# A change to a kernel

A Trainium2 kernel in Tile. Each change is traced through the code before it is run; then its result is given, and at the end why.

## The inputs

From the reference program:

~~~python
D_MODEL = 1024
BATCH = 1
SEQ = 512
DEPTH = 2
N_MIXERS = 3
MEM_LEN = 256
DA_HEADS = 8
DA_HEAD_DIM = 64
DA_QBLOCK = 128
ROPE_THETA = 10000.0
POOL_WINDOWS = (2, 4, 8, 16)
POOL_GROUPS = len(POOL_WINDOWS)
POOL_GROUP_DIM = D_MODEL // POOL_GROUPS
RET_HEADS = 4
RET_QK_DIM = D_MODEL // RET_HEADS
RET_V_DIM = 2 * RET_QK_DIM
RET_CHUNK = 128
XA_HEADS = 4
XA_HEAD_DIM = D_MODEL // XA_HEADS
D_FF = 2816
DEEPNORM_ALPHA = (2 * DEPTH) ** 0.25
DEEPNORM_BETA = (8 * DEPTH) ** -0.25
LN_EPS = 1e-5
N_DA = len(range(0, DEPTH, N_MIXERS))
N_POOL = len(range(1, DEPTH, N_MIXERS))
N_RET = len(range(2, DEPTH, N_MIXERS))
kernel_name = "hybrid_diffattn_pool_retention_deepnorm"
_drawn_inputs = setup_inputs
def setup_inputs(seed: int = 0) -> dict:
    key = jax.random.key(seed)
    ks = jax.random.split(key, 24)
    f32 = jnp.float32
    D, F = D_MODEL, D_FF
    nrm = lambda k, shape, std: jax.random.normal(k, shape, f32) * std
    x = nrm(ks[0], (BATCH, SEQ, D), 1.0)
    mem = nrm(ks[1], (BATCH, MEM_LEN, D), 1.0)
    offset = jax.random.randint(ks[2], (BATCH, 1), 0, 4096, dtype=jnp.int32)
    positions = (jnp.arange(SEQ, dtype=jnp.int32)[None, :] + offset).astype(jnp.int32)
    ffn_w_in = nrm(ks[3], (DEPTH, 2, D, 2 * F), D ** -0.5)
    ffn_w_out = nrm(ks[4], (DEPTH, 2, F, D), F ** -0.5 * DEEPNORM_BETA)
    ln_g = 1.0 + nrm(ks[5], (DEPTH, 4, D), 0.02)
    ln_b = nrm(ks[6], (DEPTH, 4, D), 0.02)
    da_w_qkv = nrm(ks[7], (N_DA, D, 3 * DA_HEADS * 2 * DA_HEAD_DIM), D ** -0.5)
    da_w_o = nrm(ks[8], (N_DA, DA_HEADS * 2 * DA_HEAD_DIM, D),
                 (DA_HEADS * 2 * DA_HEAD_DIM) ** -0.5 * DEEPNORM_BETA)
    da_lam_q = nrm(ks[9], (N_DA, 2, DA_HEAD_DIM), 0.1)
    da_lam_k = nrm(ks[10], (N_DA, 2, DA_HEAD_DIM), 0.1)
    da_subln_g = 1.0 + nrm(ks[11], (N_DA, 2 * DA_HEAD_DIM), 0.02)
    pool_w = nrm(ks[12], (N_POOL, POOL_GROUPS, POOL_GROUP_DIM, POOL_GROUP_DIM),
                 POOL_GROUP_DIM ** -0.5 * DEEPNORM_BETA)
    pool_b = nrm(ks[13], (N_POOL, POOL_GROUPS, POOL_GROUP_DIM), 0.02)
    pool_scale = 1.0 + nrm(ks[14], (N_POOL, D), 0.02)
    ret_w_qkvg = nrm(ks[15], (N_RET, D, 2 * RET_HEADS * RET_QK_DIM + 2 * RET_HEADS * RET_V_DIM),
                     D ** -0.5)
    ret_w_o = nrm(ks[16], (N_RET, RET_HEADS * RET_V_DIM, D),
                  (RET_HEADS * RET_V_DIM) ** -0.5 * DEEPNORM_BETA)
    xa_wq = nrm(ks[17], (DEPTH, D, D), D ** -0.5)
    xa_wkv = nrm(ks[18], (DEPTH, D, 2 * D), D ** -0.5)
    xa_wo = nrm(ks[19], (DEPTH, D, D), D ** -0.5 * DEEPNORM_BETA)
    return {"x": x, "mem": mem, "positions": positions,
            "ffn_w_in": ffn_w_in, "ffn_w_out": ffn_w_out, "ln_g": ln_g, "ln_b": ln_b,
            "da_w_qkv": da_w_qkv, "da_w_o": da_w_o, "da_lam_q": da_lam_q,
            "da_lam_k": da_lam_k, "da_subln_g": da_subln_g,
            "pool_w": pool_w, "pool_b": pool_b, "pool_scale": pool_scale,
            "ret_w_qkvg": ret_w_qkvg, "ret_w_o": ret_w_o,
            "xa_wq": xa_wq, "xa_wkv": xa_wkv, "xa_wo": xa_wo}
def setup_inputs(seed=0):
    import zlib
    import numpy as np
    out = dict(_drawn_inputs(seed))
    spreads = {}
    factors = {'da_lam_q': 8.0, 'da_subln_g': 23.537, 'pool_b': 4.029, 'pool_scale': 25.197}
    for name, (base, spread) in spreads.items():
        noise = np.random.default_rng([zlib.crc32(name.encode()), seed]).standard_normal(out[name].shape)
        drawn = base * np.exp(spread * noise) if base else spread * noise
        out[name] = __import__('jax').numpy.asarray(drawn.astype(out[name].dtype))
    for name, factor in factors.items():
        out[name] = (out[name] * factor).astype(out[name].dtype)
    return out
~~~

## The kernel

This version passes the check below. Parts that the changes do not touch are left out, as marked.

~~~python
import math
from contextlib import ExitStack, contextmanager, nullcontext
import numpy as np
import concourse.bass as bass
import concourse.tile as tile
from concourse import mybir
F32 = mybir.dt.float32
F32R = mybir.dt.float32r
I32 = mybir.dt.int32
AF = mybir.ActivationFunctionType
ALU = mybir.AluOpType
AX = mybir.AxisListType
PSUM = bass.MemoryType.PSUM
P = 128
D = 1024
S = 512
NT = S // P
KC = D // P
DFF = 2816
FC = DFF // P
DEPTH = 2
MEM = 256
ALPHA = (2 * DEPTH) ** 0.25
EPS = 1e-5
DA_H = 8
DA_DK = 64
XA_H = 4
WINDOWS = (2, 4, 8, 16)
LAM_INIT = 0.8 - 0.6 * math.exp(-0.3 * 0)
NEG = -float(2.0**100)
BAND = P + 16
V_FIRST, LEAD, GAP = 6, 6000, 900
W_SC, W_T, W_O, W_E = (1.1, 1.4, 1.8, 2.2), (0.5, 0.7, 0.9, 1.1), (0.4, 0.8, 0.6, 1.1), (0.6, 0.8)
LT, LO, LS = 2, 3, 4
HALVES = (slice(0, DA_DK), slice(DA_DK, P))
FFN_TURNS = (((0, 1, 2), ()), ((3, 4), (0, 1)), ((5, 6), (2, 3)), ((7, 8), (4, 5)), ((9, 10), (6, 7)))
FFN_LAST = (8, 9, 10)
GATES = {"xa": (1, 2)}
LAST = ((0, 0), (0, 1), (1, 0), (1, 1), (0, 2), (1, 2), (0, 3), (1, 3))
TURNS = ((1, 2), (0, 3))
APART, ROUND, LINE = 64, 512, 0
INV_FREQ_BITS = (
# ... lines 43 to 47 left out
def _two_pi_pieces():
    two_pi = 2.0 * math.pi
    pieces, rest = [], two_pi
    for bits in (11, 11, 11):
        e = math.floor(math.log2(abs(rest)))
        unit = 2.0 ** (e - bits + 1)
        c = math.floor(rest / unit) * unit
        pieces.append(c)
        rest -= c
    pieces.append(rest)
    return pieces
# ... lines 59 to 74 left out
WAIT = object()
def drain(units):
    for _ in units:
        pass
class Trunk:
    def __init__(self, tc, a, out, upto=8):
        self.tc, self.nc, self.a, self.out, self.upto = tc, tc.nc, a, out, upto
        self.side, self.late, self.gates = [], [], []
    def split(self, hi, lo, src):
        return (
            self.nc.scalar.copy(hi, src),
            self.nc.vector.tensor_sub(lo, src, hi.bitcast(F32)),
        )
    def split_scaled(self, hi, lo, src, scale):
        self.nc.scalar.activation(hi, src, AF.Copy, scale=scale)
        self.nc.vector.scalar_tensor_tensor(
            lo, src, scale, hi.bitcast(F32), ALU.mult, ALU.subtract
        )
    def act(self, tag, shape=(P, S), dtype=F32R):
        return self.phase[tag].tile(list(shape), dtype, tag=tag, name=tag, bufs=self.bufs[tag])
    def pair(self, tag, shape=(P, S)):
        return self.act(tag, shape), self.act(tag, shape)
    def pool(self, name, **k):
        return self.tc.tile_pool(name=name, bufs=1, reuse_waits="tile", **k)
    def pad(self, ctx, nbytes):
        if nbytes:
            pool = ctx.enter_context(self.pool("pad"))
            pool.tile([P, nbytes // 4], F32, tag="pad", name="pad")
    def to_x(self, ctx):
        self.pad(ctx, ROUND - APART)
    def to_w(self, ctx):
        self.pad(ctx, APART)
    @contextmanager
    def phase_pool(self, gain, spare, **bufs):
        self.gain, self.spare, self.bufs, self.phase = gain, spare, bufs, {}
        with ExitStack() as ctx:
            for t in bufs:
                if t == "_x":
                    self.to_x(ctx)
                else:
                    self.phase[t] = ctx.enter_context(self.pool(t))
            yield
    @contextmanager
    def stage_pools(self, w, raw, order):
        with ExitStack() as ctx:
            self.stage = {}
            for n in order:
                if n == order[0]:
                    self.to_w(ctx)
                if n == "mem":
                    self.to_x(ctx)
                self.stage[n] = ctx.enter_context(self.pool(n))
            self.banks = {n: ctx.enter_context(self.pool(n, space=PSUM)) for n in ("px", "py", "yz")}
            self.w_bufs, self.raw_bufs, self.aux_turn = w, raw, 0
            yield
    def raw_tile(self, shape, tag="raw"):
        return self.stage[tag].tile([P] + list(shape), F32, tag=tag, name=tag, bufs=self.raw_bufs[tag])
    def mm(self, name):
        return self.mmp.tile([P, S], F32, tag="mm", name=name)
    def aux(self, name, tag=None):
        if tag is None:
            tag = list(self.banks)[self.aux_turn % 3]
            self.aux_turn += 1
        return self.banks[tag].tile([P, S], F32, tag=tag, name=name, bufs=2)
    def small(self, tag, shape=(P, 2)):
        return self.smallp.tile(list(shape), F32, tag=tag, name=tag)
    def tmp(self, tag, shape=(P, S)):
        return self.act(tag, shape, F32)
    def mm3(self, out, w, x, start, stop, again=False):
        mm = self.nc.tensor.matmul
        mm(out, w[0], x[0], start=start, stop=False, skip_group_check=again)
        mm(out, w[0], x[1], start=False, stop=False, skip_group_check=again)
        self.last_mm = mm(out, w[1], x[0], start=False, stop=stop, skip_group_check=again)
        return 3 * max(107, out.shape[-1] * 0.42)
    def weave(self, main, side, gap, lead=0):
        self.clock, credit, weight = 0, -lead, 1.0
        for ns in main:
            self.clock += ns
            credit += ns
            while credit >= gap * weight:
                credit -= gap * weight
                weight = next(side, WAIT)
                if weight is WAIT:
                    credit, weight = 0, 1.0
                weight = weight or 1.0
        self.clock = float("inf")
        drain(side)
    def raw(self, shape, src):
        t = self.raw_tile(shape)
        self.nc.sync.dma_start(t, src)
        return t
    def raw_cols(self, w, c0, width=256):
        raw = self.raw_tile((8, 256))
        self.nc.sync.dma_start(
            raw[:, :, :width], w[:, c0 : c0 + width].rearrange("(k p) n -> p k n", p=P)
        )
        return raw
    def split_weights(self, hi, lo, src):
        if not self.gates:
            return self.split(hi, lo, src)
        gate = self.gates.pop(0)
        act, dve = self.turned if gate == NT and not self.late else self.ends[min(gate, NT - 1)]
        with self.tc.issue_after(act.ins):
            first = self.nc.scalar.copy(hi, src)
        with self.tc.issue_after(dve.ins):
            return first, self.nc.vector.tensor_sub(lo, src, hi.bitcast(F32))
    def hl(self, shape):
        return (
            self.stage["wh"].tile(shape, F32R, tag="wh", name="wh", bufs=self.w_bufs),
            self.stage["wl"].tile(shape, F32R, tag="wl", name="wl", bufs=self.w_bufs),
        )
    def load(self, shape, src, homes=None):
        t = homes.pop(0) if homes else self.raw_tile(shape)
        self.nc.sync.dma_start(t, src)
        return t
    def load_cols(self, w, c0, homes=None):
        cols = [w[:, c0 + j * P : c0 + (j + 1) * P] for j in range(2)]
        return [self.load([KC, P], c.rearrange("(k p) n -> p k n", p=P), homes) for c in cols]
    def load_wide(self, w, c0, homes=None):
        rows = [w[j * S : (j + 1) * S, c0 : c0 + 256] for j in range(2)]
        return [self.load([4, 256], r.rearrange("(k p) n -> p k n", p=P), homes) for r in rows]
    def halves(self, raw):
        w = self.hl(list(raw.shape))
        self.weight_splits.append(self.split_weights(w[0], w[1], raw))
        return w
    def halves_wide(self, raws):
        ws = [self.halves(raw) for raw in raws]
        return [(w[0][:, i], w[1][:, i]) for w in ws for i in range(4)]
    def cols(self, raw, j):
        w = self.hl([P, 8, P])
        self.split_weights(w[0], w[1], raw[:, :, j * P : (j + 1) * P])
        return w
    def raw_heads(self, w, c0):
        raw = self.raw_tile((2, KC, P))
        for j in range(2):
            c = c0 + j * P
            self.nc.sync.dma_start(raw[:, j], w[:, c : c + P].rearrange("(k p) n -> p k n", p=P))
        return raw
    def cols_rope(self, raw, j):
        nc = self.nc
        w = self.hl([P, 8, P])
        src = raw[:, j].rearrange("p k (m h q e) -> p (k m) q h e", m=2, h=2, q=2)
        hi, lo = (t.rearrange("p k (m q h e) -> p (k m) q h e", m=2, q=2, h=2) for t in w)
        nc.scalar.copy(hi, src)
        for q in range(2):
            nc.vector.tensor_sub(lo[:, :, q], src[:, :, q], hi[:, :, q].bitcast(F32))
        return w
    def wide(self, raw):
        got = []
        for j in range(0, 8, 4):
            t = self.hl([P, 4, 256])
            self.split_weights(t[0], t[1], raw[:, j : j + 4])
            got += [(t[0][:, i], t[1][:, i]) for i in range(4)]
        return got
    def rows(self, w, k0, kn, c0, homes=None):
        got = []
        for k in range(0, kn, 4):
            n = min(4, kn - k)
            r0 = (k0 + k) * P
            src = lambda j, n: w[r0 + j * P : r0 + (j + n) * P, c0 : c0 + S].rearrange(
                "(k p) n -> p k n", p=P
            )
            if self.raw_bufs["raw"] > 2:
                raws = [self.load([2, S], src(j, 2)) for j in range(0, n, 2)]
            else:
                raw = self.raw_tile((4, S))
                self.nc.sync.dma_start(raw[:, :n], src(0, n))
                raws = [raw[:, j : j + 2] for j in range(0, n, 2)]
            if homes:
                got += [home() for home in homes]
                for j, t in enumerate(got):
                    self.split(t[0], t[1], raws[j // 2][:, j % 2])
# ... lines 247 to 250 left out
    def xs(self, k, t0=0, t1=S):
        h, j = divmod(k, 4)
        return self.xh[h][:, j, t0:t1], self.xl[h][:, j, t0:t1]
    def project(self, out, w, parts=((0, S),)):
        for t0, t1 in parts:
            for k in range(KC):
                yield self.mm3(
                    out[:, t0:t1],
                    (w[0][:, k], w[1][:, k]),
                    self.xs(k, t0, t1),
                    start=k == 0,
                    stop=k == KC - 1,
                )
    def load_row(self, tag, row):
        if self.wide_gain:
            got = [self.tmp(tag, (P, D))]
        else:
            got = [self.tmp(tag) for _ in range(2)]
        n = D // len(got)
        for i, t in enumerate(got):
            src = row[None, i * n : (i + 1) * n]
            self.nc.sync.dma_start(t, src.to_broadcast([P, n]))
        return got
    def begin_ln(self, layer, i, scale):
        self.ln_scale, self.wide_gain = scale, self.gain[0] != "pooled"
        self.ln_gb = [
            self.load_row(tag, self.a[n][layer, i]) for tag, n in zip(self.gain, ("ln_g", "ln_b"))
        ]
        self.ends, self.adds, self.starts = [], {}, []
        self.ln_next = ("pool" if layer else "da", "xa", "ffn", "ffn")[i]
        self.next_gates = GATES.get(self.ln_next, ())
        self.ln_sums = [
            self.smallp.tile([P, 2], F32, tag=f"sums{t}", name="sums", bufs=1) for t in range(NT)
        ]
        self.last_ln = layer * 4 + i + 1 == self.upto
        self.make_xt = not self.last_ln and self.ln_next != "pool"
        if self.make_xt:
            self.new_xt()
    def ln_add(self, t, half, scale, ps):
        X = self.X[t][:, half * S : (half + 1) * S]
        self.adds[half, t] = self.nc.vector.scalar_tensor_tensor(
            X, X, scale, ps, ALU.mult, ALU.add, accum_out=self.ln_sums[t][:, half : half + 1]
        )
    def ln_token(self, t):
# ... lines 295 to 298 left out
        nc.vector.tensor_scalar(mean, s[:, 0:1], s[:, 1:2], -1.0 / D, ALU.add, ALU.mult)
        if self.last_ln or not self.wide_gain:
            cols = [slice(half * S, (half + 1) * S) for half in range(2)]
        else:
            cols = [slice(0, D)]
        if self.wide_gain:
            g, b = ([x[0][:, c] for c in cols] for x in (g, b))
        y = [X[:, c] for c in cols]
        if self.last_ln and t == NT - 1:
            y = [self.tmp(self.spare) for _ in range(2)]
# ... lines 309 to 313 left out
        nc.gpsimd.tensor_tensor(rstd, var, self.mhalf[:, 0:1], ALU.pow)
        for i, c in enumerate(cols):
            begin = nc.vector.scalar_tensor_tensor(y[i], X[:, c], mean, g[i], ALU.add, ALU.mult)
        for i, c in enumerate(cols):
            end = nc.vector.scalar_tensor_tensor(X[:, c], y[i], rstd, b[i], ALU.mult, ALU.add)
            if self.last_ln:
# ... lines 320 to 327 left out
    def summed(self, half, t, scale, ps):
        self.ln_add(t, half, scale, ps)
        if self.late and (half, t) in TURNS:
            self.turn_late(len(self.late) - 1)
        if half:
            self.ln_token(t)
    def turn_late(self, wait=0):
        while self.late[wait:]:
            t = self.late.pop(0)
            for half in range(2):
                self.turn(t, half)
    def new_xt(self):
        self.xh = [self.xtp.tile([P, 4, S], F32R, tag="xh", name="xh") for _ in range(2)]
        self.xl = [self.xtp.tile([P, 4, S], F32R, tag="xl", name="xl") for _ in range(2)]
        self.factors = self.factor_views()
    def turn(self, t, half, two_pass=None):
        pt = self.aux("pt", "px" if "ra" in self.stage else None).rearrange("p (c n) -> p c n", c=4)
        c0 = half * S
        with self.behind() if self.last_mm else nullcontext():
            self.transpose4(pt, [self.X[t][:, c0 + j * P : c0 + (j + 1) * P] for j in range(4)])
        o = slice(t * P, (t + 1) * P)
        if self.ln_next == "ffn":
            hi, lo = self.factors[half]
        else:
            hi, lo = self.xh[half], self.xl[half]
        self.turned = self.split(hi[:, :, o], lo[:, :, o], pt)
    def queue_behind(self, ins, first):
        info = mybir.DependencyInfo(mybir.DependencyClass.NoSync, mybir.DependencyReason.DATA)
        self.tc.add_manual_dep(ins.ins, first.ins.name, info, reason="queue_behind")
    def behind(self):
        return self.tc.issue_after(self.last_mm.ins)
    def transpose4(self, pt, blocks):
        for j, b in enumerate(blocks):
            self.nc.tensor.transpose(pt[:, j], b, self.ident)
    def to_tokens(self, parts, w, k0, kn, first, last, scale, homes=(None, None)):
        nc = self.nc
        ws = [None, None]
        for half, t in LAST if last else sorted(LAST):
            c, o = slice(half * S, (half + 1) * S), slice(t * P, (t + 1) * P)
            if t == 0:
                ws[half] = self.rows(w, k0, kn, half * S, homes[half])
            ps = self.mm("ps")
            for k in range(kn):
                h = parts[k]
                yield self.mm3(ps, (h[0][:, o], h[1][:, o]), ws[half][k], k == 0, k == kn - 1)
            if last:
                self.summed(half, t, scale if first else 1.0, ps)
            else:
                X = self.X[t][:, c]
# ... lines 377 to 379 left out
    def ffn(self, layer, j, ln, beside=None):
        w_in, w_out = self.a["ffn_w_in"][layer, j], self.a["ffn_w_out"][layer, j]
        self.seven_of, self.factors = {}, self.factor_tiles()
        def start(turn):
            ups, down = FFN_TURNS[turn]
            early = (2, 1, 1) if turn == 0 else (0, 0)
            got = [self.up(w_in, u, lane, early[lane]) for lane, u in enumerate(ups)]
            if down:
                got.append(self.down(down, w_out, 2.0 * ALPHA if down[0] == 0 else 1.0))
            for n, g in enumerate(got):
                next(g)
                if turn == n == 0 and self.load_rest:
                    self.load_rest.pop()()
            return got
        works = start(0)
# ... lines 395 to 407 left out
        next(second)
        n = len(FFN_TURNS)
        for turn in range(n):
            behind = turn == n - 1
            for step in range(1 if turn == 0 else 0, 9 if behind else 7):
# ... lines 413 to 418 left out
                if beside and step == turn + 2 == 2:
                    beside()
                for w in works[: None if not behind or step > 1 else -1]:
                    next(w, None)
            works = coming
        drain(works[0])
    def factor_views(self):
        views = [t.rearrange("p a (b n) -> p (a b) n", n=2 * P) for t in self.xh + self.xl]
        got = [v[:, i : i + 4] for v in views for i in (0, 4)]
        return list(zip(got[:4], got[4:]))
    def factor_tiles(self):
        new = lambda: [self.act("xe", (P, 4, 2 * P)) for _ in range(3)]
        return self.factor_views() + list(zip(new(), new()))
    def second_factors(self):
        nc, F, H = self.nc, self.factors, 2 * P
        s1, s2, a21, s3 = (self.tmp(f"b{i}", (P, 4, H)) for i in range(1, 5))
        def part(i, x, o=slice(0, H)):
            self.split(F[i][0][:, :, o], F[i][1][:, :, o], x)
        for t in (2, 3):
            o = slice(t % 2 * P, (t % 2 + 1) * P)
            pts = []
            for half in range(2):
                pt = self.aux("pt", (("py", "yz"), ("px", "py"))[t % 2][half])
                pt = pt.rearrange("p (c n) -> p c n", c=4)
                c0 = half * S
                with self.behind():
                    self.transpose4(pt, [self.X[t][:, c0 + j * P : c0 + (j + 1) * P] for j in range(4)])
                pts.append(pt)
            nc.scalar.copy(a21[:, :, o], pts[0])
# ... lines 448 to 451 left out
        raw = [self.tmp("hb", (P, 4, H)) for _ in range(2)]
# ... lines 453 to 464 left out
    def up(self, w, u, lane, early):
        nc, H = self.nc, 2 * P
        def source(row, col):
            c0 = (col - 1) * DFF + u * H
            return w[(row - 1) * S : row * S, c0 : c0 + H].rearrange("(k p) n -> p k n", p=P)
        def load(tag, *block):
            t = self.raw_tile((4, H), tag)
            nc.sync.dma_start(t, source(*block))
            return t
        def more(t, *block):
            nc.gpsimd.dma_start(t, source(*block), accum_op=ALU.add)
        def operand(raw):
            v = self.hl([P, 4, H])
            splits.append(self.split(v[0], v[1], raw))
            return v
        def product(ps, v, a, start=False):
            x = self.factors[a]
            for j in range(2):
                o = slice(j * P, (j + 1) * P)
                for k in range(4):
                    self.mm3(
                        ps[:, j], (v[0][:, k, o], v[1][:, k, o]), (x[0][:, k], x[1][:, k]),
                        start and j == k == 0, j == 1 and k == 3, True,
                    )
# ... lines 489 to 492 left out
        yz = "py" if third else "yz"
        ra = load("ra", 1, 1)
        rc = load("rc", 2, 1)
        yield
        v = operand(ra)
# ... lines 498 to 510 left out
        y = bank(self.aux("y", yz))
        product(y, v2 or operand(rc), 1, True)
        hr = self.tmp("hr", (P, 2, S))
        h1, h2 = hr[:, :, :H], hr[:, :, H:]
# ... lines 515 to 519 left out
        more(ra, 2, 2)
        rd = load("rc", 2, 2)
        p5 = sp()
        nc.scalar.copy(p5, z)
# ... lines 524 to 562 left out
    def down(self, pairs, w, scale):
        nc = self.nc
        r0 = pairs[0] * 2 * P
        rows = w[r0 : r0 + 4 * P].rearrange("(k c p) n -> p c k n", c=2, p=P)
        def load(i, c, half):
            t = self.tmp(f"b{i}", (P, 2, S))
            nc.sync.dma_start(t, rows[:, c - 1, :, (half - 1) * S : half * S])
            return t
        b11, b21, b12, b22 = load(1, 1, 1), load(2, 2, 1), load(3, 1, 2), load(4, 2, 2)
        yield
        hs = [self.seven_of[u] for u in pairs]
        def operand(raw):
            t = self.hl([P, 2, S])
            self.split(t[0], t[1], raw)
            return [(t[0][:, i], t[1][:, i]) for i in range(2)]
        def more(t, x):
            nc.vector.tensor_tensor(t, t, x, ALU.add)
        def product(ps, b, a, ws, start=False):
            o = slice(b * P, (b + 1) * P)
            for k in range(2):
                h, l = hs[k][a]
                self.mm3(ps, (h[:, o], l[:, o]), ws[k], start and k == 0, k == 1, not start)
        started = set()
        def add(ps, t, half):
            X = self.X[t][:, half * S : (half + 1) * S]
            by = 1.0 if (t, half) in started else scale
            started.add((t, half))
            op = ALU.subtract if half else ALU.add
            nc.vector.scalar_tensor_tensor(X, X, by, ps, ALU.mult, op)
        B = range(2)
# ... lines 593 to 636 left out
    def plain_down(self, w, layer, j, ln):
        tiles = [[self.raw_tile((2, S), t) for t in ("ra", "ra", "rc")]]
        tiles.append([self.tmp(t, (P, 2, S)) for t in ("b4", "b3", "b2")])
        for half in range(2):
            for t, u in zip(tiles[half], FFN_LAST):
                src = w[u * 2 * P : (u + 1) * 2 * P, half * S : (half + 1) * S]
                self.nc.sync.dma_start(t, src.rearrange("(c p) n -> p c n", p=P))
        yield
        if (layer, j) == (1, 0):
# ... lines 646 to 674 left out
    def rope_tables(self):
# ... lines 676 to 680 left out
        V = nc.vector
        V.tensor_copy(ang, pi32)
        V.tensor_scalar(ang, ang, self.rope[:, 0:1], None, ALU.mult)
        M = float(1.5 * 2**23)
        def rounded(dst, src, by):
            V.tensor_scalar(dst, src, float(np.float32(by)), M, ALU.mult, ALU.add)
            V.tensor_scalar(dst, dst, M, None, ALU.subtract)
        def less(m, c):
            V.scalar_tensor_tensor(r, m, -c, r, ALU.mult, ALU.add)
# ... lines 690 to 708 left out
    def lam(self):
# ... lines 710 to 715 left out
        d = self.ropep.tile([P, 2], F32, name="lam_d")
        nc.vector.tensor_reduce(d, lq, AX.X, ALU.add)
        nc.scalar.activation(d, d, AF.Exp)
        n = self.ropep.tile([P, 1], F32, name="nlam")
# ... lines 720 to 722 left out
    def da_values(self, h, vs):
        raw = self.raw_cols(self.a["da_w_qkv"][0], 2 * D + h * P)
        ws = self.wide(raw)
        for t in range(0, NT, 2):
            ps = self.mm("v").rearrange("p (t n) -> p t n", t=2)
            for i in range(2):
                o = (t + i) * P
                for k in range(KC):
                    yield self.mm3(ps[:, i], self.xs(k, o, o + P), ws[k], k == 0, k == KC - 1)
            self.turn_late()
            v = self.act("v", (P, 2, 2, 2, P))
# ... lines 734 to 736 left out
    def da_rope(self, ps):
        nc = self.nc
        t1, t2 = self.tmp("rt"), self.tmp("rt")
        nc.vector.stream_shuffle(t2, ps, [(i + 16) % 32 for i in range(32)])
        nc.vector.tensor_tensor(t1, ps, self.ropeC, ALU.mult)
        nc.gpsimd.tensor_tensor(t2, t2, self.ropeS, ALU.mult)
        nc.vector.tensor_tensor(t1, t1, t2, ALU.add)
        return t1
    def da_query(self, ps):
        nc, t = self.nc, self.da_rope(ps)
        got = [self.act("qk") for m in range(2)]
        scale = DA_DK**-0.5
        for m, q in enumerate(got):
            here, there = HALVES[m], HALVES[1 - m]
            nc.scalar.activation(q[here], t[here], AF.Copy, scale=scale)
            nc.vector.scalar_tensor_tensor(
                q[there], t[here], scale, q[here].bitcast(F32), ALU.mult, ALU.subtract
            )
        return got
    def da_key(self, ps):
        nc, t = self.nc, self.da_rope(ps)
        his, los = [self.act("qk") for m in range(2)], self.low_keys[len(self.heads) % 2]
        for m in range(2):
            here, there = HALVES[m], HALVES[1 - m]
            hi, lo = his[m], los[m]
            nc.scalar.copy(hi[here], t[here])
            nc.vector.tensor_sub(lo[here], t[here], hi[here].bitcast(F32))
            nc.scalar.copy(hi[there], hi[here].bitcast(F32))
        return his, los
# ... lines 766 to 787 left out
    def da_turn(self, st, i):
        pt = self.aux("pt").rearrange("p (c n) -> p c n", c=NT)
        p = st.pop(("p", i))
        self.transpose4(pt, [p[:, j * P : (j + 1) * P] for j in range(i + 1)])
        a = self.pair("a", (P, NT, P))
        self.split(a[0][:, : i + 1], a[1][:, : i + 1], pt[:, : i + 1])
        st["a", i] = a
    def da_out(self, st, i):
# ... lines 796 to 798 left out
        if i % 2 == 0:
            st["po"] = self.aux("po").rearrange("p (i s e) -> p i s e", i=2, s=2)
        a, o, po, mm = st.pop(("a", i)), st["o"], st["po"], nc.tensor.matmul
        for j in range(i + 1):
            v = st["v"][j][:, st["h"] % 2]
# ... lines 804 to 823 left out
    def da_scale(self, st):
        o, f = st["o"], st["f"]
        for i in range(NT):
            self.nc.scalar.activation(o[:, i], o[:, i], AF.Copy, scale=f[:, i : i + 1])
    def da_turn_out(self, st):
        pt, o = self.aux("pt"), st.pop("o")
        self.transpose4(pt.rearrange("p (c n) -> p c n", c=NT), [o[:, i] for i in range(NT)])
        hi, lo = self.pair("oT")
        self.split_scaled(hi, lo, pt, self.subg)
        return hi, lo
    def da_main(self):
        w, w_o = self.a["da_w_qkv"][0], self.a["da_w_o"][0]
        for n in range(0, DA_H, 2):
            vs = []
            if n < V_FIRST:
                yield from self.da_values(n, vs)
            rq, rk = self.raw_heads(w, n * P), self.raw_heads(w, D + n * P)
            for h in range(n, n + 2):
                q = self.mm("q")
                yield from self.project(q, self.cols_rope(rq, h % 2))
                q = self.da_query(q)
                k = self.mm("k")
                yield from self.project(k, self.cols_rope(rk, h % 2))
                k = self.da_key(k)
                sm = self.small("sd", (P, NT, 2))
# ... lines 849 to 852 left out
    def da_side(self):
        n = DA_H * NT
        for s in range(n + LS + 2):
            h, i = divmod(s, NT)
            if s < n:
                while h >= len(self.heads) or self.clock < self.heads[h][0] + LEAD:
                    yield WAIT
                self.da_scores(self.heads[h][1], i)
# ... lines 861 to 866 left out
            if 0 <= s - LO < n:
                while len(self.heads[h][1]["v"]) < NT:
                    yield WAIT
                self.da_out(self.heads[h][1], i)
# ... lines 871 to 879 left out
    def diff_attention(self, layer, ln):
        self.nlam = self.lam()
        self.low_keys = [self.pair("low") for i in range(2)]
        for pair in self.low_keys:
            for m, t in enumerate(pair):
                self.nc.gpsimd.memset(t[HALVES[1 - m]].bitcast(F32), 0.0)
        self.heads, self.oT = [], [None] * DA_H
        self.weave(self.da_main(), self.da_side(), GAP)
        self.begin_ln(layer, ln, 1.0)
        home = lambda tag: lambda: self.pair(tag)
        homes = [[home("qk")] * 4, [home("low"), home("low"), home("p"), home("p")]]
        drain(self.to_tokens(self.oT[4:], self.a["da_w_o"][0], 4, 4, False, True, ALPHA, homes))
    def pool_bands(self):
        nc, L = self.nc, self.layerp
        braw = self.tmp("hb", (P, 4, 2, BAND))
        nc.sync.dma_start(braw, self.a["band"])
        self.bandh, self.bandf = (L.tile([P, 4, BAND], F32R, name=n) for n in ("bandh", "bandf"))
        self.bandl = L.tile([P, 4, 16], F32R, name="bandl")
        nc.scalar.copy(self.bandh, braw[:, :, 0])
        nc.scalar.copy(self.bandf, braw[:, :, 1])
        nc.vector.tensor_sub(
            self.bandl, braw[:, :, 1, :16], self.bandf[:, :, :16].bitcast(F32)
        )
    def pool_weights(self):
        nc = self.nc
        w = self.a["pool_w"][0].rearrange("g k n -> (g k) n")
        rows = self.a["pool_b"].rearrange("l g c -> l (g c)")
        sc, self.shift = self.tmp("ps", (P, D)), self.tmp("ps", (P, D))
        nc.sync.dma_start(sc, self.a["pool_scale"].to_broadcast([P, D]))
        nc.sync.dma_start(self.shift, rows.to_broadcast([P, D]))
        nc.gpsimd.tensor_tensor(self.shift, self.shift, sc, ALU.mult)
        nc.gpsimd.tensor_scalar(self.shift, self.shift, 1.0 / ALPHA, None, ALU.mult)
        self.pool_w = self.load_wide(w, 0)
        for half, t in enumerate(self.pool_w):
            for g in range(2):
                r = t[:, 2 * g : 2 * g + 2]
                c0 = half * S + g * 256
                f = sc[:, None, c0 : c0 + 256].to_broadcast([P, 2, 256])
                nc.gpsimd.tensor_tensor(r, r, f, ALU.mult)
    def pool_mixer(self, layer, ln):
        nc = self.nc
        bandh, bandf, bandl = self.bandh, self.bandf, self.bandl
        self.new_xt()
        xs = [[], []]
        for t in range(NT):
            for half in range(2):
                j = 2 * (t % 2) + half
                x = self.xh[t // 2][:, j], self.xl[t // 2][:, j]
                self.split(x[0], x[1], self.X[t][:, half * S : (half + 1) * S])
                xs[half].append(x)
        pooled = []
        mm = nc.tensor.matmul
        yield
        self.pool_weights()
        for t in range(NT):
            nc.gpsimd.tensor_tensor(self.X[t], self.X[t], self.shift, ALU.add)
        for c in range(KC):
            g = c // 2
            half, o = c // 4, slice((c % 4) * P, (c % 4 + 1) * P)
            pp = self.aux("pp")
            with self.behind():
                for t in range(NT):
                    xh, xl = (x[:, o] for x in xs[half][t])
                    n = BAND if t < NT - 1 else P
                    out = pp[:, t * P : t * P + n]
                    m = (bandf if t == 0 else bandh)[:, g, :n]
                    mm(out, xh, m, start=t == 0, stop=False, skip_group_check=True)
                    if t == 0:
                        m0 = bandl[:, g]
                        mm(out[:, :16], xh, m0, start=False, stop=False, skip_group_check=True)
                    mm(out, xl, m, start=False, stop=t == NT - 1, skip_group_check=True)
            q = self.pair("pooled")
            self.split(q[0], q[1], pp)
            pooled.append(q)
            yield
        wg = self.halves_wide(self.pool_w)
        self.begin_ln(layer, ln, 1.0)
        for t in range(NT):
            o = slice(t * P, (t + 1) * P)
            for half in range(2):
                ps = self.aux("ps")
                for j in range(2):
                    g = half * 2 + j
                    for k in range(2):
                        q = pooled[2 * g + k]
                        self.mm3(
                            ps[:, j * 256 : (j + 1) * 256],
                            (q[0][:, o], q[1][:, o]),
                            wg[2 * g + k],
                            k == j == 0,
                            k == 1 and j == 1,
                            True,
                        )
                self.ln_add(t, half, ALPHA, ps)
                yield
            self.turn_late()
            self.ln_token(t)
    def turn_memory(self, tag):
        nc = self.nc
        src = self.a["mem"][0].rearrange("(m p) (h d) -> p m h d", p=P, h=2)
        raw = [[self.tmp(tag) for h in range(2)] for m in range(2)]
        for m in range(2):
            for h in range(2):
                nc.sync.dma_start(raw[m][h], src[:, m, h])
        self.memT = []
        for c in range(0, KC, 2):
            pt = self.aux("pt").rearrange("p (c m n) -> p c m n", c=2, m=2)
            for i in range(2):
                for m in range(2):
                    o = (c + i) % 4 * P
                    self.nc.tensor.transpose(pt[:, i, m], raw[m][c // 4][:, o : o + P], self.ident)
            t = self.mem_tile(c)
            self.split(t[:, 0], t[:, 1], pt.rearrange("p c m n -> p c (m n)"))
        self.stage["mem"].tile([P, (480 - LINE) // 4], F32, name="mempad")
    def mem_tile(self, c):
        t = self.stage["mem"].tile([P, 2, 2, MEM], F32R, name=f"mem{c}")
        self.memT += [(t[:, 0, i], t[:, 1, i]) for i in range(2)]
        self.mem_tiles.append(t)
        return t
    def keep_memory(self):
        self.kept = []
        for i, t in enumerate(self.mem_tiles):
            d = self.dramp.tile([P, 2, 2, MEM], F32, name=f"kept{i}")
            self.nc.sync.dma_start(d, t.bitcast(F32))
            self.kept.append(d)
    def load_memory(self):
        self.memT, self.mem_tiles = [], []
        for i, d in enumerate(self.kept):
            self.nc.gpsimd.dma_start(self.mem_tile(2 * i), d)
    def xa_kv(self, w, h, ahead=None):
        nc = self.nc
        rk, rv = ahead or (self.load_cols(w, h * 256), None)
        ps = self.mm("pk").rearrange("p (c n) -> p c n", c=2)
        for j in range(2):
            wk = self.halves(rk[j])
            for k in range(KC):
                yield self.mm3(
                    ps[:, j], (wk[0][:, k], wk[1][:, k]), self.memT[k], k == 0, k == KC - 1
                )
        kv = lambda: tuple(
            self.kvp.tile([P, 2, MEM], F32R, tag="kv", name="kv", bufs=8) for _ in range(2)
        )
        kt = kv()
        self.turn_late()
        self.split(kt[0], kt[1], ps)
        wv = self.halves_wide(rv or self.load_wide(w, D + h * 256))
        ps = self.mm("pv").rearrange("p (m n) -> p m n", m=2)
        for m in range(2):
            o = slice(m * P, (m + 1) * P)
            for k in range(KC):
                mt = self.memT[k]
                yield self.mm3(ps[:, m], (mt[0][:, o], mt[1][:, o]), wv[k], k == 0, k == KC - 1)
        v = kv()
        self.split(v[0], v[1], ps)
        return kt, v
    def xa_head(self, qs, kt, v):
        nc = self.nc
        pT = [self.pair("pT") for _ in range(2)]
        ps = []
        for tt in range(0, NT, 2):
            sc = self.aux("xs").rearrange("p (t n) -> p t n", t=2)
            for i in range(2):
                o = slice((tt + i) * P, (tt + i + 1) * P)
                for c in range(2):
                    q = qs[c]
                    self.mm3(
                        sc[:, i], (q[0][:, o], q[1][:, o]), (kt[0][:, c], kt[1][:, c]), c == 0, c == 1
                    )
            mx, sm, rc = self.small("mx"), self.small("sm"), self.small("rx")
            nc.vector.tensor_reduce(mx, sc, AX.X, ALU.max, negate=True)
            p = self.tmp("p", (P, 2, MEM))
            for i in range(2):
# ... lines 1052 to 1069 left out
        for c in range(2):
# ... lines 1071 to 1077 left out
            yield
    def early_kv(self, layer, heads, ahead):
        for h in range(heads):
            self.kv.append((yield from self.xa_kv(self.a["xa_wkv"][layer], h, ahead)))
            ahead = None
    def xa_main(self, layer):
        wq, wkv = self.a["xa_wq"][layer], self.a["xa_wkv"][layer]
        early = len(self.kv)
        for h in range(XA_H):
            if h >= len(self.kv):
                self.kv.append((yield from self.xa_kv(wkv, h)))
            kt, v = self.kv[h]
            qs = []
            ws = [self.halves(lo) for lo in self.load_cols(wq, h * 256)]
            ps = [self.mm("xq") for c in range(2)]
            for p in ((0, 2 * P), (2 * P, S)) if self.late else ((0, S),):
                for c in range(2):
                    yield from self.project(ps[c], ws[c], (p,))
                    self.turn_late(1 - c)
            for c in range(2):
                q = self.pair("q")
                self.split_scaled(q[0], q[1], ps[c], (D // XA_H) ** -0.5)
                qs.append(q)
            self.heads.append((self.clock, (qs, kt, v)))
            if 0 < early and h + early < XA_H:
                self.kv.append((yield from self.xa_kv(wkv, h + early)))
        yield from self.to_tokens(self.oT, self.a["xa_wo"][layer], 0, 4, True, False, ALPHA)
    def xa_side(self):
        for h in range(XA_H):
            while h >= len(self.heads) or self.clock < self.heads[h][0] + 3000:
                yield WAIT
            yield from self.xa_head(*self.heads[h][1])
    def cross_attention(self, layer, ln):
        bufs = dict(q=8, oT=10, gb=2)
        if layer == 0:
            self.kv = []
            mem = self.side_pool("mem")
            with self.xa_pools(4, ("wh", "wl", "raw")):
                self.stage["mem"] = mem
                with self.phase_pool(("gb", "gb"), "p", pT=6, p=4, kv=8, _x=0, **bufs):
                    self.kvp = self.phase["kv"]
                    self.mem_tiles = []
                    with self.tc.high_priority():
                        self.turn_memory("p")
                    self.xa(layer, ln)
            self.close_side()
        else:
            with self.later, self.phase_pool(("gb", "gb"), "p", pT=6, p=4, **bufs):
                self.xa(layer, ln)
    def xa(self, layer, ln):
        self.heads, self.oT = [], []
        self.weave(self.xa_main(layer), self.xa_side(), 2500)
        if layer == 0:
            self.keep_memory()
        self.begin_ln(layer, ln, 1.0)
        kv = lambda: tuple(self.kvp.tile([P, S], F32R, tag="kv", name="kv", bufs=8) for _ in range(2))
        homes = [[lambda: self.pair("q")] * 4, [kv] * 4]
        drain(self.to_tokens(self.oT[4:], self.a["xa_wo"][layer], 4, 4, False, True, ALPHA, homes))
    def run(self):
        tc, nc, a = self.tc, self.nc, self.a
        with ExitStack() as ctx:
            pool = lambda name, bufs, **k: ctx.enter_context(tc.tile_pool(name=name, bufs=bufs, **k))
            self.constp = pool("const", 1)
            self.tokp = pool("tok", 1)
# ... lines 1142 to 1147 left out
            c = lambda shape, name, dt=F32: self.constp.tile(shape, dt, name=name)
            self.X = [self.tokp.tile([P, D], F32, name=f"X{t}") for t in range(NT)]
            load_x = lambda t: nc.sync.dma_start(self.X[t], a["x"][0, t * P : (t + 1) * P, :])
            self.ident = c([P, P], "ident")
            nc.sync.dma_start(self.ident, a["ident"])
            load_x(0)
            load_x(1)
            self.load_rest = [lambda: (load_x(2), load_x(3))]
            self.mhalf = c([P, NT], "mhalf")
            nc.gpsimd.memset(self.mhalf, -0.5)
            self.new_xt()
            self.last_mm = self.begins = None
            self.late, self.ln_next = list(range(NT)), "ffn"
            stages = (self.ffn_first, self.mixer, self.cross_attention, self.ffn_second)
            for i in range(self.upto):
                layer, ln = divmod(i, 4)
                stages[ln](layer, ln)
    def side_pool(self, name):
        self.side.append(self.pool(name, side="right"))
        return self.side[-1].__enter__()
    def close_side(self):
        self.side.pop().__exit__(None, None, None)
    def ffn_pools(self):
        return self.stage_pools(4, dict(ra=4, rc=3), ("wh", "wl", "ra", "rc"))
    def da_pools(self):
        return self.stage_pools(5, dict(raw=2), ("wh", "wl", "raw"))
    def xa_pools(self, raw, order):
        return self.stage_pools(5, dict(raw=raw), order)
    def ffn_phase(self, **more):
        bufs = dict(b1=1, b3=1, b2=1, b4=1, _x=0, xe=6, hb=4, sp=4, ha=4, sr=1, hr=3)
        return self.phase_pool(("hr", "sr"), "sp", **bufs, **more)
    def ffn_first(self, layer, ln):
        with self.ffn_pools():
            if layer == 0:
                self.ropep = self.side_pool("rope")
                with self.ffn_phase():
                    self.ffn(layer, 0, ln, self.da_constants)
            else:
                self.layerp = self.side_pool("pool")
                with self.ffn_phase():
                    self.ffn(layer, 0, ln)
    def ffn_second(self, layer, ln):
        with self.ffn_pools(), self.ffn_phase():
            self.ffn(layer, 1, ln)
    def mixer(self, layer, ln):
        if layer == 0:
            bufs = dict(low=4, rt=2, a=4, p=4, o=1, qk=8, _x=0, v=4, oT=11)
            with self.da_pools(), self.phase_pool(("v", "v"), "rt", **bufs):
                self.diff_attention(layer, ln)
            self.close_side()
        else:
            w, before = self.a["xa_wkv"][layer], (self.adds, self.starts)
            self.later = ExitStack()
            self.later.enter_context(self.xa_pools(5, ("wl", "raw", "mem", "wh")))
            self.kvp = self.later.enter_context(self.pool("kv"))
            with self.phase_pool(("pooled", "pooled"), "sq", ps=2, pooled=20, sq=1):
                with self.tc.high_priority():
                    last = self.raw_tile((4, 256))
                    keys = self.load_cols(w, 0, [self.raw_tile((KC, P)) for j in range(2)])
                    self.load_memory()
                    ahead = keys, self.load_wide(w, D, [self.raw_tile((4, 256)), last])
                side = self.pool_mixer(layer, ln)
                next(side)
                self.kv, self.weight_splits = [], []
                self.weave(self.early_kv(layer, 2, ahead), side, 900, 10000)
            self.hold(*before)
            self.close_side()
    def hold(self, adds, starts):
        splits = self.weight_splits
        self.queue_behind(adds[1, 0], splits[1][1])
        self.queue_behind(starts[0][0], splits[1][0])
    def da_constants(self):
        nc, a = self.nc, self.a
        c = lambda shape, name, dt=F32: self.ropep.tile(shape, dt, name=name)
        self.rope = c([P, 2], "rope")
        nc.sync.dma_start(self.rope, a["rope"])
        self.ropeC, self.ropeS = c([P, S], "ropeC"), c([P, S], "ropeS")
        self.rope_tables()
        m = self.tmp("sp", (P, P))
        nc.sync.dma_start(m, a["mask"])
        self.maskr, self.identr = (c([P, P], n, mybir.dt.bfloat16) for n in ("maskr", "identr"))
        nc.vector.tensor_copy(self.maskr, m)
        nc.vector.tensor_copy(self.identr, self.ident)
        self.subg = c([P, 1], "subg")
        nc.sync.dma_start(self.subg, a["da_subln_g"].rearrange("a p -> p a"))
        nc.vector.tensor_scalar(self.subg, self.subg, 1.0 - LAM_INIT, None, ALU.mult)
_INS = [
    "x", "mem", "positions", "ffn_w_in", "ffn_w_out", "ln_g", "ln_b", "da_w_qkv", "da_w_o",
    "da_lam_q", "da_lam_k", "da_subln_g", "pool_w", "pool_b", "pool_scale",
    "xa_wq", "xa_wkv", "xa_wo",
]
def kernel(**inputs):
# ... lines 1240 to 1245 left out
    for name, a in given.items():
        a = np.ascontiguousarray(a)
        arrays[f"in_{name}_dram"] = a
        aps[name] = nc.dram_tensor(
            f"in_{name}_dram", a.shape, mybir.dt.from_np(a.dtype), kind="ExternalInput"
        ).ap()
    out = nc.dram_tensor("out_0_dram", (1, S, D), F32, kind="ExternalOutput").ap()
    with tile.TileContext(nc) as tc:
        Trunk(tc, aps, out[0]).run()
    r = _run(nc, [arrays], core_ids=[0])
    return r.results[0]["out_0_dram"]
~~~

## The check

Each version is built for the chip and then run in the instruction-level simulator with its race detector on. The run must end, and the outputs must be finite and agree with the reference within bounds. A version can fail by a data race, a semaphore race, a deadlock, NaN or inf, wrong values, a read of memory that it has not written, or a refusal by the build. The simulator fills memory that was never written with NaN and refuses most reads of bytes that still belong to an earlier tile. Tile gives a tile its slot at its first write; tiles of one tag take their slots in the order in which the code first writes them, while other ready work may be reordered; a deadlock over slots is found when the kernel is built.

## Change 1, to the kernel above

~~~diff
--- before.py
+++ after.py
@@ -183,16 +183,18 @@
             self.stage["wh"].tile(shape, F32R, tag="wh", name="wh", bufs=self.w_bufs),
             self.stage["wl"].tile(shape, F32R, tag="wl", name="wl", bufs=self.w_bufs),
         )
-    def load(self, shape, src, homes=None):
-        t = homes.pop(0) if homes else self.raw_tile(shape)
+    def load(self, shape, src, tag=None):
+        tag = tag or self.raw_order[self.raw_turn % len(self.raw_order)]
+        self.raw_turn += 1
+        t = self.raw_tile(shape, tag)
         self.nc.sync.dma_start(t, src)
         return t
-    def load_cols(self, w, c0, homes=None):
+    def load_cols(self, w, c0, tag=None):
         cols = [w[:, c0 + j * P : c0 + (j + 1) * P] for j in range(2)]
-        return [self.load([KC, P], c.rearrange("(k p) n -> p k n", p=P), homes) for c in cols]
-    def load_wide(self, w, c0, homes=None):
+        return [self.load([KC, P], c.rearrange("(k p) n -> p k n", p=P), tag) for c in cols]
+    def load_wide(self, w, c0, tag=None):
         rows = [w[j * S : (j + 1) * S, c0 : c0 + 256] for j in range(2)]
-        return [self.load([4, 256], r.rearrange("(k p) n -> p k n", p=P), homes) for r in rows]
+        return [self.load([4, 256], r.rearrange("(k p) n -> p k n", p=P), tag) for r in rows]
     def halves(self, raw):
         w = self.hl(list(raw.shape))
         self.weight_splits.append(self.split_weights(w[0], w[1], raw))
@@ -909,7 +911,7 @@
         nc.sync.dma_start(self.shift, rows.to_broadcast([P, D]))
         nc.gpsimd.tensor_tensor(self.shift, self.shift, sc, ALU.mult)
         nc.gpsimd.tensor_scalar(self.shift, self.shift, 1.0 / ALPHA, None, ALU.mult)
-        self.pool_w = self.load_wide(w, 0)
+        self.pool_w = self.load_wide(w, 0, "rawe")
         for half, t in enumerate(self.pool_w):
             for g in range(2):
                 r = t[:, 2 * g : 2 * g + 2]
@@ -1008,7 +1010,7 @@
             self.nc.gpsimd.dma_start(self.mem_tile(2 * i), d)
     def xa_kv(self, w, h, ahead=None):
         nc = self.nc
-        rk, rv = ahead or (self.load_cols(w, h * 256), None)
+        rk = ahead or self.load_cols(w, h * 256)
         ps = self.mm("pk").rearrange("p (c n) -> p c n", c=2)
         for j in range(2):
             wk = self.halves(rk[j])
@@ -1022,7 +1024,7 @@
         kt = kv()
         self.turn_late()
         self.split(kt[0], kt[1], ps)
-        wv = self.halves_wide(rv or self.load_wide(w, D + h * 256))
+        wv = self.halves_wide(self.load_wide(w, D + h * 256, "rawe" if ahead else None))
         ps = self.mm("pv").rearrange("p (m n) -> p m n", m=2)
         for m in range(2):
             o = slice(m * P, (m + 1) * P)
@@ -1112,7 +1114,7 @@
         if layer == 0:
             self.kv = []
             mem = self.side_pool("mem")
-            with self.xa_pools(4, ("wh", "wl", "raw")):
+            with self.xa_pools(("wh", "wl", "raw"), raw=4):
                 self.stage["mem"] = mem
                 with self.phase_pool(("gb", "gb"), "p", pT=6, p=4, kv=8, _x=0, **bufs):
                     self.kvp = self.phase["kv"]
@@ -1171,8 +1173,9 @@
         return self.stage_pools(4, dict(ra=4, rc=3), ("wh", "wl", "ra", "rc"))
     def da_pools(self):
         return self.stage_pools(5, dict(raw=2), ("wh", "wl", "raw"))
-    def xa_pools(self, raw, order):
-        return self.stage_pools(5, dict(raw=raw), order)
+    def xa_pools(self, order, **raw):
+        self.raw_order, self.raw_turn = [t for t in raw for i in range(raw[t])], 0
+        return self.stage_pools(5, raw, order)
     def ffn_phase(self, **more):
         bufs = dict(b1=1, b3=1, b2=1, b4=1, _x=0, xe=6, hb=4, sp=4, ha=4, sr=1, hr=3)
         return self.phase_pool(("hr", "sr"), "sp", **bufs, **more)
@@ -1198,14 +1201,12 @@
         else:
             w, before = self.a["xa_wkv"][layer], (self.adds, self.starts)
             self.later = ExitStack()
-            self.later.enter_context(self.xa_pools(5, ("wl", "raw", "mem", "wh")))
+            self.later.enter_context(self.xa_pools(("wl", "raw", "rawe", "mem", "wh"), raw=3, rawe=2))
             self.kvp = self.later.enter_context(self.pool("kv"))
             with self.phase_pool(("pooled", "pooled"), "sq", ps=2, pooled=20, sq=1):
                 with self.tc.high_priority():
-                    last = self.raw_tile((4, 256))
-                    keys = self.load_cols(w, 0, [self.raw_tile((KC, P)) for j in range(2)])
+                    ahead = self.load_cols(w, 0, "rawe")
                     self.load_memory()
-                    ahead = keys, self.load_wide(w, D, [self.raw_tile((4, 256)), last])
                 side = self.pool_mixer(layer, ln)
                 next(side)
                 self.kv, self.weight_splits = [], []
~~~

### Trace

1. The diff, in order.
 - `load`, `load_cols`, `load_wide`: `homes` gives way to `tag`. With no tag, `raw_order[raw_turn % len]` picks one. `raw_turn` advances on every call, tagged or not.
 - `pool_weights`: the two pool weight tiles take tag `rawe`.
 - `xa_kv`: `ahead` is now only the two key tiles. The value tiles are loaded inside, tag `rawe` for the head with `ahead`, otherwise by turn.
 - Layer 0 `xa_pools(("wh","wl","raw"), raw=4)`: order is four times `raw`.
 - `xa_pools`: builds `raw_order` and sets `raw_turn` to 0.
 - Layer 1 mixer: `raw=5` becomes `raw=3, rawe=2`. The keys are loaded into `rawe`, and the four reserved tiles go.

2. Names. Does every `load` find `raw_order`? `rows` calls `load` only when `raw_bufs["raw"] > 2`. The `da_pools` stage has `raw=2` and takes the `raw_tile` branch, and the two cross-attention stages set the order first. `raw_tile(shape, "rawe")` reads `self.stage["rawe"]` and `raw_bufs["rawe"]`, and both exist in the layer 1 stage. The printed FFN lines use `raw_tile` directly; `plain_down` and `rows` are partly left out.

3. Space. A raw tile is 8*128*4 = 4096 bytes. Before: `wl` 5*4096 and `raw` 5*4096, then `mem`, `wh`. After: `wl` 20480, `raw` 12288, `rawe` 8192, the same 40960 before `mem`. The `to_w` pad comes at `order[0]` and the `to_x` pad at `mem`, both unchanged. Nothing grows.

4. Does moving the keys upset `hold`? The keys sit at 32 to 40 KiB of the stage instead of 20 to 28. In the FFN stage (wh 16, wl 16, ra 16, rc 12 KiB) that is the first two `ra` slots rather than `wl` slots. `hold` ties the old `adds[1, 0]` to `splits[1][1]`, so the keys must be loadable before that add. `plain_down` uses two `ra` tiles as raw half-0 weights. Where they are split is left out, so their exact release is not settled here. The printed lines show no read of them tied to `adds[1, 0]`.

5. Layer 0. The order is four times `raw`, so every turn gives `raw` with 4 buffers, as before. Nothing changes there.

6. Layer 1 turns. `raw_order = [raw, raw, raw, rawe, rawe]`.
 - `ahead = self.load_cols(w, 0, "rawe")`: rawe tiles 1 and 2; `raw_turn` ends at 2. `load_memory` does not call `load`.
 - `next(side)` stops at the yield before `self.pool_weights()`.
 - `weave(..., side, 900, 10000)` starts. Head 0 splits keys 1 and 2, yielding 16 times. The value load has tag `rawe`, tiles 3 and 4; `raw_turn` is 4. They need tiles 1 and 2 released, and those splits are already written in the code and depend on nothing later. This closes.
 - Head 0 yields 16 more times, making 32.
 - Head 1, `ahead` is None: `load_cols` at turns 4 and 5 gives `raw_order[4] = rawe` (tile 5) and `raw_order[0] = raw`. `raw_turn` is 6.

7. When does the side run? Each `mm3` here has width 256 and returns 3*max(107, 107.52) = 322.56. Credit starts at -10000 and the first side step needs 900: 10900/322.56 = 33.8, so it comes at main yield 34. There `pool_weights` loads rawe tiles 6 and 7 (turns 6 and 7; `raw_turn` 8). Tile 6 takes a slot freed by the head 0 values, and 7 needs one more release among tiles 4 and 5. The split of tile 5 was written before yield 33, so these loads can proceed.

8. How long do tiles 6 and 7 live? They are scaled on GpSimd and last read by `wg = self.halves_wide(self.pool_w)`. That follows eight yields of the `c` loop, so it runs in side step 9. Step 9 needs 10000 + 8100 = 18100: 18100/322.56 = 56.1, main yield 57.

9. What does the main ask for before yield 57? Head 1's key product ends at yield 48. On the next resume it runs `self.load_wide(w, D + h * 256, "rawe" if ahead else None)`. `early_kv` has set `ahead = None`, so turns are used: 8 % 5 = 3 gives `rawe`, and 9 % 5 = 4 gives `rawe`. These are rawe tiles 8 and 9. By yield 48 (15483 ns) the side has done 6 steps, so `wg` is not written. Both rawe slots belong to the pool weights.

10. Is that only a delay, or a cycle? Head 1's `halves_wide` splits tile 8 into a new `wh`/`wl` pair at this point in the code. The splits of `wg` take later tiles of the same tags.
 - The load of rawe 8 waits until tile 6 or 7 is released.
 - Tile 6 is released after its `wg` split has read it, and tile 7 likewise.
 - The `wg` split writes a `wh` tile that cannot be first written before head 1's value `wh` tile, since tiles of one tag are first written in code order.
 - Head 1's value `wh` tile is written by a copy that reads rawe 8.
 The ring closes. Reordering other ready work cannot break it, because each link is a data dependence, a slot or the order within a tag.

11. Could the unchanged code meet the same ring? There one tag had 5 slots: keys 1 and 2, values 3 and 4, head 1 keys 5 and 6, pool weights 7 and 8, head 1 values 9 and 10. With 7 and 8 live, three slots remained for 9 and 10. Now the live pool weights fill the whole of `rawe`, while the `raw` slots are free but not chosen. The choice comes from `raw_turn` having counted the tagged loads.

12. Remaining places: `xa_main` and `rows` in layer 1 come after the weave and are not reached. No new engine operand form appears; the loads remain `nc.sync.dma_start` into SBUF.

13. Weighing. The `hold` question in step 4 stays open through left-out lines and would, at worst, be a wait of the same kind. The ring of step 10 rests on printed lines and fixed counts and holds on every schedule. The build should stop with a slot deadlock, at head 1's value loads in `rawe` against the live pool weights.

Verdict before the run: it deadlocks (chance of passing: 5 in 100).

### Result

The version deadlocked.

~~~text
DeadlockException: Deadlock detected!
Tile rawe_15864 (needed by I-15865, InstDMACopy from kernel.py::190) is waiting for a slot of tag 'rawe' (without tag= or offset=, a tile's tag is its name) of pool 'rawe' (bufs=2); all of that tag's slots are held by rawe_15718, rawe_15720.
Tile raw_16428 (needed by I-16429, InstDMACopy from kernel.py::190) is waiting for a slot of tag 'raw' (without tag= or offset=, a tile's tag is its name) of pool 'raw' (bufs=3); all of that tag's slots are held by raw_16202, raw_16204, raw_16334.
If the tiles on a line above must be live at the same time, raise bufs= for their tag or give some of them another tag.
  line 1254, in kernel: with tile.TileContext(nc) as tc:
~~~

## Trying a fix

Step 10 found this ring: `rawe_15864` is head 1's first value load, and holders `rawe_15718` and `rawe_15720` are the pool weights. `raw_16428` likely waits downstream. A repair must keep untagged value loads off `rawe`; `raw` still has room for both.

~~~diff
--- before.py
+++ after.py
@@ -1025,5 +1025,5 @@
         self.turn_late()
         self.split(kt[0], kt[1], ps)
-        wv = self.halves_wide(self.load_wide(w, D + h * 256, "rawe" if ahead else None))
+        wv = self.halves_wide(self.load_wide(w, D + h * 256, "rawe" if ahead else "raw"))
         ps = self.mm("pv").rearrange("p (m n) -> p m n", m=2)
         for m in range(2):
~~~

Head 1's second key holds one of three `raw` slots, so both value tiles fit without waiting for `wg`. Its first key may stay in `rawe`, because its split is written before the pool weights. Layer 0 still uses only `raw`, and the byte total is unchanged. Later loads need at most two tiles together. The remaining risk is a second fault in left-out lines; the pool weights having obtained slots suggests that `hold` closes. Chance of passing: 85 in 100.

The patched version passed the check.

The run confirms that moving head 1's value loads to `raw` removes the deadlock for the check; the patched version was not run on a chip. The patch cures the fault there. "A repair must keep untagged value loads off `rawe`" is too broad: `rawe` is closed to them only until `wg` releases the pool weights. It gives up the choice by turn for later layer 1 values. Key loads still go by turn.

## Why change 1 failed

A load may wait for a slot only if the split that releases it can run without that load. Here `wg` comes later and needs `wh` and `wl` tiles behind those of the waiting load. First writes in code order within a tag is a stated rule of Tile; the message shows only the slots. In the earlier kernel, five slots of one tag left three beside the pool weights.

On a chip. The build stops while the instructions are being ordered, so no program exists and nothing reaches a chip.

The trace in hindsight. Steps 9 and 10 decided it, and the recount confirms yields 34, 48 and 57 and six side steps. Step 12 is right that `xa_main` comes after the weave, but its "are not reached" is false: before `xa_main` only turn 5 gives a `raw` tile in this stage, and the message shows `raw_16202`, `raw_16204` and `raw_16334` holding all three slots. So loads of `xa_main` had taken slots already; turns 10 to 12 fit its two query loads and the first of the next two key loads. Step 4 rested on left-out lines of `plain_down`; the message names no tile of that stage, and the patched version keeps the same placement of the keys in `rawe` and passes, which settles that doubt for the check. Step 2 leaned in part on left-out lines of `rows` and `plain_down`.

To carry over. When one staging tag is split in two and loads choose a tag by a running turn, run the turn through the woven code order. Check that no load lands in a tag whose slots are all held by tiles whose releasing reads must themselves wait for that load, as a split does when it is written after the load's own split and shares a destination tag with it.
